# Gated ReLU MLP by Winograd block products with a checked fallback

A Trainium2 kernel in Tile, and a series of changes to it. Each change is traced through the code, then its result is given.

The kernel runs both matrix products in four sets of 1024 tokens, each set split into 2 by 2 blocks and multiplied with seven Winograd products in fp16 operands and fp32 PSUM, except that `Plain` multiplies the first four hidden blocks of set 0 directly. `Block` and `Plain` build the gated activation into `g`, 16 blocks of 128 hidden units per set, and `mm2_stream` multiplies `g` by `w2` and stores the output. `manual_schedule` names all five engines, so each one issues in the order of the code, where `SLOT` and `PERIOD` place block `jb`'s product at `jb * PERIOD` plus its slot; Tile adds the waits between engines and gives out the PSUM slots of `psx`, `psy` and `psw`. Block sums of `x` and `g` come from DVE and Pool, and those of `w2` from accumulating DMAs. Square sums of the inputs in `st` decide whether the general path repeats the work in float32r.

## The reference

~~~python
import numpy as np
def setup_inputs():
    batch, seq, dim, hidden = 16, 256, 512, 2048
    return {
        "x": np.random.randn(batch, seq, dim).astype(np.float32),
        "w1": np.random.randn(dim, hidden * 2).astype(np.float32),
        "w2": np.random.randn(hidden, dim).astype(np.float32),
    }
def reference(x: np.ndarray, w1: np.ndarray, w2: np.ndarray) -> np.ndarray:
    h = x @ w1
    gate, value = np.split(h, 2, axis=-1)
    h = np.maximum(gate, 0) * value
    return (h @ w2).astype(np.float32)
import numpy as _np_drawn
_drawn = setup_inputs
def setup_inputs():
    _np_drawn.random.seed(210056761)
    return _drawn()
~~~

## The kernel

This version passes the check below.

~~~python
from contextlib import ExitStack
import concourse.bass as bass
import concourse.tile as tile
from concourse import bass_utils, mybir
from concourse._compat import with_exitstack
from concourse.masks import make_identity
dt = mybir.dt
F32, F32R, F16 = dt.float32, dt.float32r, dt.float16
ADD, SUB = mybir.AluOpType.add, mybir.AluOpType.subtract
MAX, MULT = mybir.AluOpType.max, mybir.AluOpType.mult
LE, GE, LT, ABS_MAX = (getattr(mybir.AluOpType, n) for n in ("is_le", "is_ge", "is_lt", "abs_max"))
COPY, SQUARE = mybir.ActivationFunctionType.Copy, mybir.ActivationFunctionType.Square
ENG = mybir.EngineType
P = 128
TH = 512
PERIOD = 7
NWARM = 8
NFILL = 2
NPLAIN = 4
HIGH, LOW = 512.0, 32.0
GS = 2.0 ** -19
SLOT = {"P1": 0, "P5": 1, "P2": 3, "P6": 4, "P3": 5, "P7": 9, "P4": 13}
HALF = 256
NHC = 8
@with_exitstack
def kernel_body(ctx: ExitStack, tc: tile.TileContext, x, w1, w2, out):
    nc = tc.nc
    x2 = x.flatten_outer_dims()
    out2 = out.flatten_outer_dims()
    flagpool = ctx.enter_context(tc.tile_pool(name="flagpool", bufs=1))
    flag = flagpool.tile([1, 1], dt.int32, name="flag")
    with ExitStack() as fast:
        unfit = fast_way(fast, tc, x2, w1, w2, out2, flag)
    with tc.If(unfit > 0, label="general"):
        with ExitStack() as general:
            general_way(general, tc, x2, w1, w2, out2)
def general_way(ctx, tc, x2, w1, w2, out2):
    nc = tc.nc
    T, D = x2.shape
    H, DO = w2.shape
    NK, NH = D // P, H // P
    wp = ctx.enter_context(tc.tile_pool(name="g_w", bufs=1))
    xp = ctx.enter_context(tc.tile_pool(name="g_x", bufs=2))
    ps = ctx.enter_context(tc.tile_pool(name="g_ps", bufs=2, space=bass.MemoryType.PSUM))
    ident = wp.tile([P, P], F32, name="g_ident")
    make_identity(nc, ident)
    w1_sb = wp.tile([P, NK, 2 * H], F32R, name="g_w1")
    w2_sb = wp.tile([P, NH, DO], F32R, name="g_w2")
    for k in range(NK):
        for j in range(0, 2 * H, 1024):
            t = xp.tile([P, 1024], F32, name="g_t", tag="g_t")
            nc.sync.dma_start(out=t, in_=w1[k * P:(k + 1) * P, j:j + 1024])
            nc.vector.tensor_copy(out=w1_sb[:, k, j:j + 1024], in_=t)
    for h in range(NH):
        t = xp.tile([P, DO], F32, name="g_t", tag="g_t")
        nc.sync.dma_start(out=t, in_=w2[h * P:(h + 1) * P, :])
        nc.vector.tensor_copy(out=w2_sb[:, h], in_=t)
    for c in range(T // TH):
        xt = xp.tile([P, NK, TH], F32R, name="g_xt", tag="g_xt")
        for b in range(TH // P):
            t = xp.tile([P, D], F32, name="g_t", tag="g_t")
            nc.sync.dma_start(out=t, in_=x2[c * TH + b * P:c * TH + (b + 1) * P, :])
            for k in range(NK):
                p = ps.tile([P, TH], F32, name="g_p", tag="g_p")
                nc.tensor.transpose(p[:, :P], t[:, k * P:(k + 1) * P], ident)
                nc.vector.tensor_copy(out=xt[:, k, b * P:(b + 1) * P], in_=p[:, :P])
        g = xp.tile([P, NH, TH], F32R, name="g_g", tag="g_g", bufs=1)
        for h in range(NH):
            gate = ps.tile([P, TH], F32, name="g_p", tag="g_p")
            value = ps.tile([P, TH], F32, name="g_q", tag="g_q")
            for p, j in ((gate, h * P), (value, H + h * P)):
                for k in range(NK):
                    nc.tensor.matmul(p, w1_sb[:, k, j:j + P], xt[:, k, :], start=k == 0, stop=k == NK - 1)
            v = xp.tile([P, TH], F32, name="g_v", tag="g_v")
            nc.vector.tensor_copy(out=v, in_=value)
            nc.vector.scalar_tensor_tensor(out=g[:, h], in0=gate, scalar=0.0, in1=v, op0=MAX, op1=MULT)
        for b in range(TH // P):
            p = ps.tile([P, TH], F32, name="g_p", tag="g_p")
            for h in range(NH):
                nc.tensor.matmul(p[:, :DO], g[:, h, b * P:(b + 1) * P], w2_sb[:, h], start=h == 0, stop=h == NH - 1)
            o = xp.tile([P, DO], F32, name="g_o", tag="g_o")
            nc.vector.tensor_copy(out=o, in_=p[:, :DO])
            nc.sync.dma_start(out=out2[c * TH + b * P:c * TH + (b + 1) * P, :], in_=o)
def fast_way(ctx, tc, x2, w1, w2, out2, flag):
    nc = tc.nc
    T, D = x2.shape
    _, J = w1.shape
    H, DO = w2.shape
    SET = 2 * TH
    NS = T // SET
    NJ = H // P
    NP = NJ // 2
    NB = TH // P
    ctx.enter_context(tc.manual_schedule(engines={ENG.PE, ENG.DVE, ENG.Activation, ENG.Pool, ENG.SP}))
    wpool = ctx.enter_context(tc.tile_pool(name="wpool", bufs=1))
    xpool = ctx.enter_context(tc.tile_pool(name="xpool", bufs=1))
    gpool = ctx.enter_context(tc.tile_pool(name="gpool", bufs=1))
    tmp = ctx.enter_context(tc.tile_pool(name="tmp", bufs=4))
    dpool = ctx.enter_context(tc.tile_pool(name="dpool", bufs=1, space=bass.MemoryType.DRAM))
    psx = ctx.enter_context(tc.tile_pool(name="psx", bufs=3, space=bass.MemoryType.PSUM))
    psy = ctx.enter_context(tc.tile_pool(name="psy", bufs=3, space=bass.MemoryType.PSUM))
    psw = ctx.enter_context(tc.tile_pool(name="psw", bufs=2, space=bass.MemoryType.PSUM))
    w1_v = w1.rearrange("(e p) (g j) -> p e g j", p=P, g=2)
    w2_v = w2.rearrange("(hc p) n -> p hc n", p=P)
    x_v = x2.rearrange("(s b p) d -> s p b d", p=P, b=2 * NB)
    out_v = out2.rearrange("(s h b p) n -> s h b p n", p=P, b=NB, h=2)
    CHUNKS = ((0, 2), (2, 2), (4, 2), (6, 2), (8, 4), (12, 4))
    place = {jb + i: (c, i) for c, (jb, n) in enumerate(CHUNKS) for i in range(n)}
    wr = [wpool.tile([P, 4, 2, n * P], F16, name=f"wr{c}") for c, (_, n) in enumerate(CHUNKS)]
    wt = [wpool.tile([P, 4, 2, n * P], F16, name=f"wt{c}") for c, (_, n) in enumerate(CHUNKS)]
    w2_h = [wpool.tile([P, NJ, HALF], F16, name=f"w2_{i}") for i in range(2)]
    v_12 = wpool.tile([P, NJ, HALF], F16, name="v_12")
    v_t = {n: wpool.tile([P, NHC, HALF], F16, name=f"v_{n}") for n in ("T1", "T4")}
    v_t.update(T3=v_12[:, :NHC], T2=v_12[:, NHC:])
    x16 = {s: dpool.tile([SET, D], F16, name=f"x16_{s}") for s in range(1, NS)}
    NX = 2 * 2 * NB * NS
    NW = NX + 2 * NP
    st = wpool.tile([P, NW + NJ // 2], F32, name="st")
    def W(name, jb, n=1):
        c, i = place[jb]
        raw = {"B11": (0, 0), "B21": (2, 0), "B12": (0, 1), "B22": (2, 1)}
        js = slice(i * P, (i + n) * P)
        if name in raw:
            e, g = raw[name]
            return wr[c][:, e:e + 2, g, js]
        return wt[c][:, int(name[1]) - 1, :, js]
    V = {f"B{k + 1}{n + 1}": w2_h[n][:, k * NHC:(k + 1) * NHC] for k in range(2) for n in range(2)}
    V.update(v_t)
    TURNS = (("T1", "B12", "B11", ADD), ("T2", "B22", "T1", ADD), ("T3", "B22", "B12", ADD), ("T4", "B21", "T2", ADD))
    def w1_ops(eng, jb, n):
        for t in TURNS:
            w1_one(eng, jb, n, *t)
    def w1_one(eng, jb, n, m, a, b, o):
        eng.tensor_tensor(W(m, jb, n), W(a, jb, n), W(b, jb, n), op=o)
    def add_w2(m, v):
        nc.gpsimd.dma_start(out=V[m], in_=V[v], accum_op=ADD)
    warm = tmp.tile([P, 2, TH], F32, name="warm", tag="tmp")
    warm_b = warm.rearrange("p a t -> p (a t)").bitcast(F16)
    nc.vector.memset(warm[:, 0, :HALF], 0.0)
    ident = {t: wpool.tile([P, P], t, name=f"ident{k}") for k, t in enumerate((F32, F16))}
    gate = wpool.tile([P, 1], F32, name="gate")
    def idle(n):
        for _ in range(n):
            t = psy.tile([P, TH], F32, name="Y", tag="Y")
            nc.tensor.matmul(t, warm_b[:, :P], warm_b[:, :TH], start=True, stop=True)
    def x_tiles():
        o = {f"A{h}": xpool.tile([P, 4, TH], F16, name=f"x_A{h}") for h in (1, 2)}
        for h in (1, 2):
            for k in (1, 2):
                o[f"A{h}{k}"] = o[f"A{h}"][:, 2 * k - 2:2 * k]
        for n in ("S1", "S2", "S3", "S4"):
            o[n] = xpool.tile([P, 2, TH], F16, name=f"x_{n}")
        return o
    SUMS = (("S1", "A21", "A22", SUB), ("S2", "S1", "A11", SUB), ("S4", "A12", "S2", ADD), ("S3", "A11", "A21", SUB))
    def look(t, at, of):
        sq = tmp.tile([P, 1024], F16, name="sq", tag="sq", bufs=1)
        sq = sq[:, :of] if len(t.shape) == 2 else sq[:, :of].rearrange("p (a b) -> p a b", a=t.shape[1])
        nc.scalar.activation(sq, t, SQUARE, scale=(P / of) ** 0.5, accum_out=st[:, at:at + 1])
    WX = {"P1": ("B11", "A11"), "P2": ("B21", "A12"), "P3": ("B22", "S4"), "P4": ("T4", "A22"),
          "P5": ("T1", "S1"), "P6": ("T2", "S2"), "P7": ("T3", "S3")}
    class Block:
        def __init__(self, xo, g, jb):
            self.xo, self.g, self.jb = xo, g, jb
        def mm(self, name, ps, fresh):
            wn, xn = WX[name]
            for b in range(2):
                nc.tensor.matmul(ps, W(wn, self.jb)[:, b], self.xo[xn][:, b, :],
                                 start=fresh and b == 0, stop=b == 1, skip_group_check=True)
        def P1(self):
            self.X = psx.tile([P, TH], F32, name="X", tag="X")
            self.mm("P1", self.X, True)
            self.Y = psy.tile([P, TH], F32, name="Y", tag="Y")
            nc.scalar.copy(out=self.Y, in_=self.X)
        def P5(self):
            self.W = psw.tile([P, TH], F32, name="W", tag="W")
            self.mm("P5", self.W, True)
            pu = tmp.tile([P, 2, TH], F32, name="pu", tag="tmp")
            self.p5, self.u2 = pu[:, 0], pu[:, 1]
            nc.scalar.activation(self.p5, self.W, COPY, scale=GS)
        def P2(self):
            self.mm("P2", self.X, False)
        def P6(self):
            self.mm("P6", self.Y, False)
            nc.scalar.activation(self.u2, self.Y, COPY, scale=-GS)
        def P3(self):
            self.mm("P3", self.W, False)
            cc = tmp.tile([P, 2, TH], F32, name="cc", tag="tmp")
            self.c12, self.c22 = cc[:, 0], cc[:, 1]
            nc.vector.scalar_tensor_tensor(out=self.c12, in0=self.W, scalar=GS, in1=self.u2, op0=MULT, op1=ADD)
            nc.vector.scalar_tensor_tensor(out=self.g[:, self.jb, :TH], in0=self.X, scalar=0.0,
                                           in1=self.c12, op0=MAX, op1=MULT)
        def P7(self):
            self.mm("P7", self.Y, False)
            nc.vector.scalar_tensor_tensor(out=self.c22, in0=self.Y, scalar=-GS, in1=self.p5, op0=MULT, op1=ADD)
        def P4(self):
            self.mm("P4", self.Y, False)
        def finish(self):
            nc.vector.scalar_tensor_tensor(out=self.g[:, self.jb, TH:], in0=self.Y, scalar=0.0,
                                           in1=self.c22, op0=MAX, op1=MULT)
    class Plain:
        def __init__(self, g, jb):
            self.g, self.jb = g, jb
        def open_x(self):
            self.X = psx.tile([P, TH], F32, name="X", tag="X")
        def open_w(self):
            self.W = psw.tile([P, TH], F32, name="W", tag="W")
        def mm(self, side, a, q, n=1):
            ts = slice(q * 256, (q + n) * 256)
            ps = self.W if side else self.X
            for e in range(4):
                name = (("B11", "B21"), ("B12", "B22"))[side][e // 2]
                nc.tensor.matmul(ps[:, ts], W(name, self.jb)[:, e % 2], a[:, e, ts], start=e == 0, stop=e == 3,
                                 skip_group_check=True)
        def close(self, h):
            v = tmp.tile([P, 2, TH], F32, name="v", tag="tmp")[:, 0]
            nc.scalar.activation(v, self.W, COPY, scale=GS)
            nc.vector.scalar_tensor_tensor(out=self.g[:, self.jb, h * TH:(h + 1) * TH], in0=self.X, scalar=0.0,
                                           in1=v, op0=MAX, op1=MULT)
    def g_ops(g, gs):
        q = {"A11": g[:, :NHC, :TH], "A12": g[:, NHC:, :TH], "A21": g[:, :NHC, TH:], "A22": g[:, NHC:, TH:]}
        return {**q, **gs}
    def g_sum(eng, go, n, h0, h1):
        for m, i0, i1, op in SUMS:
            if m == n:
                eng.tensor_tensor(go[n][:, h0:h1], go[i0][:, h0:h1], go[i1][:, h0:h1], op=op)
    BESIDE = {}
    def mm2_stream(s, go):
        last = s == NS - 1
        S = {}
        def mm(name, b, ps, fresh):
            vn, gn = WX[name]
            for k in range(NHC):
                nc.tensor.matmul(ps, go[gn][:, k, b * P:(b + 1) * P], V[vn][:, k, :], start=fresh and k == 0,
                                 stop=k == NHC - 1, skip_group_check=True)
                if k < NHC - 1:
                    yield
        def take(pool, nm):
            return pool.tile([P, TH], F32, name=nm, tag=nm)[:, :HALF]
        def step(name, b):
            d = S.setdefault(b, {})
            if name == "P1":
                d["X"] = take(psx, "X")
                yield from mm("P1", b, d["X"], True)
                d["Y"] = take(psy, "Y")
                nc.scalar.copy(out=d["Y"], in_=d["X"])
            elif name == "P5":
                d["W"] = take(psw, "W")
                yield from mm("P5", b, d["W"], True)
                t = tmp.tile([P, 2, TH], F32, name="pv", tag="tmp")
                d["pu"], d["o2"] = t[:, 0].rearrange("p (a n) -> p a n", a=2), t[:, 1]
                nc.scalar.activation(d["pu"][:, 0], d["W"], COPY, scale=1 / GS)
            elif name == "P2":
                yield from mm("P2", b, d["X"], False)
                d["o1"] = tmp.tile([P, DO], F32, name="o", tag="o", bufs=4)
                nc.scalar.activation(d["o1"][:, :HALF], d["X"], COPY, scale=1 / GS)
            elif name == "P6":
                yield from mm("P6", b, d["Y"], False)
                nc.scalar.activation(d["pu"][:, 1], d["Y"], COPY, scale=-1 / GS)
            elif name == "P3":
                yield from mm("P3", b, d["W"], False)
                nc.vector.scalar_tensor_tensor(out=d["o1"][:, HALF:], in0=d["W"], scalar=1 / GS, in1=d["pu"][:, 1],
                                               op0=MULT, op1=ADD)
                nc.sync.dma_start(out=out_v[s, 0, b], in_=d["o1"])
            elif name == "P7":
                yield from mm("P7", b, d["Y"], False)
                nc.vector.scalar_tensor_tensor(out=d["o2"][:, HALF:], in0=d["Y"], scalar=-1 / GS, in1=d["pu"][:, 0],
                                               op0=MULT, op1=ADD)
                if last and b == NB - 1:
                    nc.sync.dma_start(out=out_v[s, 1, b, :, HALF:], in_=d["o2"][:, HALF:])
            else:
                yield from mm("P4", b, d["Y"], False)
                nc.scalar.activation(d["o2"][:, :HALF], d["Y"], COPY, scale=1 / GS)
                if last and b == NB - 1:
                    nc.scalar.dma_start(out=out_v[s, 1, b, :, :HALF], in_=d["o2"][:, :HALF])
                else:
                    nc.sync.dma_start(out=out_v[s, 1, b], in_=d["o2"])
            yield
        order = [("P1", 0), ("P1", 1), ("P1", 2), ("P2", 0), ("P2", 1), ("P2", 2)]
        order += [(n, b) for n in ("P5", "P6", "P3", "P7", "P4") for b in (0, 1)]
        order += [("P1", 3), ("P5", 2), ("P2", 3), ("P5", 3)]
        order += [(n, b) for n in ("P6", "P3", "P7", "P4") for b in (2, 3)]
        for i, (n, b) in enumerate(order):
            for f in BESIDE.get((s, i), ()):
                f()
            yield from step(n, b)
    MM2 = 7 * NB * NHC
    def advance(stream, n):
        for _ in range(n):
            if stream is None or next(stream, 0) == 0:
                return
    def fetch_w1(c, g):
        jb, n = CHUNKS[c]
        nc.gpsimd.dma_start(out=wr[c][:, :, g], in_=w1_v[:, :, g, jb * P:(jb + n) * P])
    def fetch_w2(i):
        ks, n = slice(i // 2 * NHC, i // 2 * NHC + NHC), i % 2
        nc.gpsimd.dma_start(out=w2_h[n][:, ks], in_=w2_v[:, ks, n * HALF:(n + 1) * HALF])
    def cast_x(s):
        nc.gpsimd.dma_start(out=x16[s], in_=x2[s * SET:(s + 1) * SET, :])
    def g_tiles():
        g = gpool.tile([P, NJ, SET], F16, name="g")
        gs = {n: gpool.tile([P, NHC, TH], F16, name=f"g_{n}") for n in ("S1", "S2", "S3", "S4")}
        return g, g_ops(g, gs)
    g, go = g_tiles()
    xf = go["S1"].rearrange("p a t -> p (a t)").bitcast(F32).rearrange("p (b d) -> p b d", b=NB)
    xh = go["S2"][:, :NB]
    wl = g[:, NJ - 4:].rearrange("p a t -> p (a t)").bitcast(F32).rearrange("p (e g j) -> p e g j", e=4, g=2)
    def turn_pair(o, b0):
        for b in (b0, b0 + 1):
            ps = psw.tile([P, 4, P], F32, name="W", tag="W")
            for e in range(4):
                nc.tensor.transpose(ps[:, e], xf[:, b, e * P:(e + 1) * P], ident[F32])
            copy = nc.scalar.copy if b % 2 else nc.vector.tensor_copy
            copy(out=o["A1"][:, :, b * P:(b + 1) * P], in_=ps)
    def turn_half(o, b0, copy):
        ps = psx.tile([P, 4, 2, P], F16, name="X", tag="X")
        for b in range(2):
            for e in range(4):
                nc.tensor.transpose(ps[:, e, b], xh[:, b0 + b, e * P:(e + 1) * P], ident[F16])
        copy(out=o["A2"][:, :, b0 * P:(b0 + 2) * P], in_=ps.rearrange("p e b t -> p e (b t)"))
    def turn_by_dma(s, o, h):
        for k in range(2):
            nc.sync.dma_start_transpose(out=o[f"A{h + 1}{k + 1}"], in_=x16[s][h * TH:(h + 1) * TH, k * 256:k * 256 + 256])
    def cast_w(g_):
        nc.scalar.copy(out=wr[0][:, :2, g_], in_=wl[:, :2, g_])
        nc.vector.tensor_copy(out=wr[0][:, 2:, g_], in_=wl[:, 2:, g_])
    rows = {}
    def fetch_rows(s, q):
        rows[s, q] = xpool.tile([P, 2, D], F16, name=f"xn{q % 2}")
        nc.sync.dma_start(out=rows[s, q], in_=x16[s][q * 256:(q + 1) * 256].rearrange("(b p) d -> p b d", p=P))
    def look_x(s, i):
        b = i // 2
        t = rows[s, b // 2][:, b % 2] if s else (xf, xh)[b // NB][:, b % NB]
        look(t[:, i % 2 * 256:i % 2 * 256 + 256], 4 * NB * s + i, 256)
    for i in range(2):
        nc.sync.dma_start(out=xf[:, 2 * i:2 * i + 2], in_=x_v[0, :, 2 * i:2 * i + 2])
        nc.sync.dma_start(out=wl[:, :, i], in_=w1_v[:, :, i, :2 * P])
    for t in ident.values():
        make_identity(nc, t)
    nc.gpsimd.tensor_copy(out=gate, in_=xf[:, 0, :1])
    fetch_w1(1, 0)
    fetch_w1(1, 1)
    for b in (0, 2):
        nc.gpsimd.dma_start(out=xh[:, b:b + 2], in_=x_v[0, :, NB + b:NB + b + 2])
    for c in range(2, len(CHUNKS)):
        for g_ in range(2):
            fetch_w1(c, g_)
    xo = x_tiles()
    plain = [Plain(g, jb) for jb in range(NPLAIN)]
    lead = Block(xo, g, NPLAIN)
    idle(NWARM)
    cast_w(0)
    turn_pair(xo, 0)
    idle(NFILL)
    plain[0].open_x()
    plain[1].open_x()
    for p in plain[:2]:
        p.mm(0, xo["A1"], 0)
    turn_pair(xo, 2)
    cast_w(1)
    for p in plain[:2]:
        p.mm(0, xo["A1"], 1)
    for p in plain[:2]:
        p.open_w()
        p.mm(1, xo["A1"], 0, 2)
        p.close(0)
    for p in plain[2:]:
        p.open_x()
        p.open_w()
        p.mm(0, xo["A1"], 0, 2)
        p.mm(1, xo["A1"], 0, 2)
        p.close(0)
        if p is plain[2]:
            turn_half(xo, 0, nc.vector.tensor_copy)
    turn_half(xo, 2, nc.scalar.copy)
    sums = list(SUMS)
    def x_sum(o):
        n, i0, i1, op = sums.pop(0)
        nc.vector.tensor_tensor(o[n], o[i0], o[i1], op=op)
    for p in plain:
        p.open_x()
        p.open_w()
        if p is plain[0]:
            for q in range(2):
                p.mm(0, xo["A2"], q)
                p.mm(1, xo["A2"], q)
        else:
            p.mm(0, xo["A2"], 0, 2)
            if p is plain[-1]:
                lead.P1()
            p.mm(1, xo["A2"], 0, 2)
        x_sum(xo)
        if p is not plain[-1]:
            p.close(1)
        look_x(0, p.jb)
    def look_w1(i):
        c, o = place[i // 2 * 2]
        look(wr[c][:, :, i % 2, o * P:(o + 2) * P], NX + i, 1024)
    def look_w2(i):
        look(w2_h[i % 2][:, i // 2 * 4:i // 2 * 4 + 4].rearrange("p h n -> p (h n)"), NW + i, 1024)
    def judge():
        n = st.shape[1]
        ok = wpool.tile([P, n], F32, name="ok")
        fit = wpool.tile([P, 2], F16, name="fit")
        nc.vector.tensor_scalar(out=ok, in0=st, scalar1=HIGH, scalar2=None, op0=LE)
        nc.vector.scalar_tensor_tensor(out=ok, in0=st, scalar=LOW, in1=ok, op0=GE, op1=MULT)
        nc.vector.memset(fit, 1.0)
        with nc.allow_low_precision("whole numbers below 2048"):
            nc.vector.tensor_reduce(out=fit[:, :1], in_=ok, axis=mybir.AxisListType.X, op=ADD)
        BESIDE[NS - 1, 12] = [lambda: count(fit, P * n)]
    def count(fit, n):
        ps = psw.tile([P, TH], F32, name="W", tag="W")
        nc.tensor.matmul(ps[:1, :1], fit[:, :1], fit[:, 1:], start=True, stop=True)
        BESIDE[NS - 1, 14] = [lambda: nc.vector.tensor_scalar(out=flag, in0=ps[:1, :1], scalar1=n - 0.5, scalar2=None,
                                                             op0=LT)]
    LOOKS = {}
    for s in range(NS):
        for i in range(4 * NB):
            if s or i >= NPLAIN:
                LOOKS[s, i] = [lambda s=s, i=i: look_x(s, i)]
    LOOKS[0, NPLAIN].insert(0, lambda: plain[-1].close(1))
    for s in range(NS - 1):
        for i in range(8):
            f = (lambda i=i + 8 * s: look_w1(i)) if s < 2 else (lambda i=i: look_w2(i))
            BESIDE[s, 7 + 2 * i] = [f]
    BESIDE[NS - 1, 6] = [judge]
    verdict = []
    BESIDE[NS - 1, 20] = [lambda: tc.mark_branch_hint_location(
        "general", engines=[ENG.PE, ENG.SP, ENG.Activation, ENG.DVE, ENG.Pool])]
    BESIDE[NS - 1, 18] = [lambda: verdict.append(nc.values_load(
        flag[0:1, 0:1], min_val=0, max_val=1, skip_runtime_bounds_check_because="a comparison wrote it"))]
    prev = None
    TAIL = 8
    BY_DVE = 2
    for s in range(NS):
        if s:
            g, go = g_tiles()
        first = NPLAIN if s == 0 else 0
        blocks = {jb: Block(xo, g, jb) for jb in range(first, NJ)}
        if s == 0:
            blocks[first] = lead
        plan = {jb * PERIOD + at: (jb, n) for jb in blocks for n, at in SLOT.items() if (s, jb, n) != (0, first, "P1")}
        last = NJ * PERIOD
        stream = mm2_stream(s, go)
        if s == 0:
            w1_ops(nc.gpsimd, 4, 2)
            fetch_w2(0)
            fetch_w2(1)
            w1_ops(nc.gpsimd, 6, 2)
            fetch_w2(2)
            fetch_w2(3)
            w1_ops(nc.gpsimd, 8, 2)
            w1_ops(nc.gpsimd, 10, 2)
            for to, v in ((V["T1"], V["B11"]), (v_12, w2_h[1]), (V["T4"], V["B21"])):
                nc.sync.dma_start(out=to, in_=v)
            for t in TURNS:
                w1_one(nc.gpsimd, 12, 4, *t)
                if t[0] == "T2":
                    add_w2("T1", "B12")
            add_w2("T3", "B22")
            add_w2("T2", "T1")
            cast_x(1)
        for at in range(first * PERIOD, last + PERIOD):
            if at in plan:
                jb, n = plan[at]
                if n == "P1" and s and jb in (4, 8):
                    fetch_rows(s, 1 + jb // 4)
                if n == "P2" and s == 0 and jb in (11, 13, 15):
                    h = jb - 11
                    if h == 4:
                        add_w2("T4", "T2")
                    for m in ("S1", "S3")[:2 - h // 4]:
                        g_sum(nc.gpsimd, go, m, h, h + 2)
                getattr(blocks[jb], n)()
                ended = jb - (n == "P7") if n == "P7" or (n, jb) == ("P4", NJ - 1) else -1
                if ended in blocks:
                    blocks[ended].finish()
                if n == "P5":
                    for f in LOOKS.get((s, jb), ()):
                        f()
                if ended >= 0 and s:
                    if ended < NHC:
                        g_sum(nc.gpsimd, go, "S3", ended, ended + 1)
                        if s == 1 and ended in (1, 4):
                            cast_x(2 + ended // 4)
                    elif ended < NJ - BY_DVE:
                        for m in ("S1", "S2", "S4"):
                            g_sum(nc.gpsimd, go, m, ended - NHC, ended - NHC + 1)
            elif at >= last:
                advance(stream, 4)
            else:
                advance(prev, 4)
        if s == 0:
            g_sum(nc.vector, go, "S1", 6, 8)
            for m in ("S2", "S4"):
                for h in (0, NHC // 2):
                    g_sum(nc.vector, go, m, h, h + NHC // 2)
            g_sum(nc.vector, go, "S3", NHC // 2, NHC)
        else:
            for m in ("S1", "S2", "S4"):
                g_sum(nc.vector, go, m, NHC - BY_DVE, NHC)
        done = 20
        if s + 1 < NS:
            xo = x_tiles()
            for h in range(2):
                turn_by_dma(s + 1, xo, h)
            for q in range(2):
                fetch_rows(s + 1, q)
            advance(stream, 100)
            sums = list(SUMS)
            for _ in SUMS:
                x_sum(xo)
            if s == 0:
                w1_ops(nc.vector, 0, 2)
                w1_ops(nc.vector, 2, 2)
            advance(stream, MM2 - TAIL - 100 - done)
        else:
            advance(stream, MM2)
        prev = stream
    return verdict[0]
_INS = ['x', 'w1', 'w2']
_OUTS = [((16, 256, 512), 'float32')]
def kernel(**inputs):
    import numpy as _np
    import concourse.bacc as _bacc
    import concourse.tile as _tile
    from concourse import mybir as _mybir
    from concourse.bass_utils import run_bass_kernel_spmd as _run
    nc = _bacc.Bacc("TRN2", target_bir_lowering=False, num_devices=1)
    arrays, args = {}, []
    for name in _INS:
        a = _np.ascontiguousarray(inputs[name])
        if a.dtype.kind in "iu":
            a = a.astype(_np.int64)
        arrays[f"in_{name}_dram"] = a
        args.append(nc.dram_tensor(f"in_{name}_dram", a.shape, _mybir.dt.from_np(a.dtype), kind="ExternalInput").ap())
    for i, (shape, dtype) in enumerate(_OUTS):
        dt = _mybir.dt.from_np(_np.dtype(dtype))
        args.append(nc.dram_tensor(f"out_{i}_dram", shape, dt, kind="ExternalOutput").ap())
    with _tile.TileContext(nc) as tc:
        kernel_body(tc, *args)
    r = _run(nc, [arrays], core_ids=[0])
    got = tuple(r.results[0][f"out_{i}_dram"] for i in range(len(_OUTS)))
    return got[0]
~~~

## The check

Each version is built for the chip and then run in the instruction-level simulator with its race detector on. The run must end, and the outputs must be finite and agree with the reference within bounds. A version can fail by a data race (a PSUM bank conflict among them), a semaphore race, a deadlock, NaN or inf, wrong values, a read of memory that it has not written, or a refusal by the build. The simulator fills memory that was never written with NaN and refuses most reads of bytes that still belong to an earlier tile. Tile gives a tile its slot at its first write; tiles of one tag take their slots in the order in which the code first writes them, while other ready work may be reordered; a deadlock over slots is found when the kernel is built.

## Change 1, to the kernel above

~~~diff
--- before.py
+++ after.py
@@ -346,7 +346,6 @@
             fetch_w1(c, g_)
     xo = x_tiles()
     plain = [Plain(g, jb) for jb in range(NPLAIN)]
-    lead = Block(xo, g, NPLAIN)
     idle(NWARM)
     cast_w(0)
     turn_pair(xo, 0)
@@ -355,13 +354,14 @@
     plain[1].open_x()
     for p in plain[:2]:
         p.mm(0, xo["A1"], 0)
+    cast_w(1)
     turn_pair(xo, 2)
-    cast_w(1)
+    for p in plain[:2]:
+        p.open_w()
+        p.mm(1, xo["A1"], 0)
     for p in plain[:2]:
         p.mm(0, xo["A1"], 1)
-    for p in plain[:2]:
-        p.open_w()
-        p.mm(1, xo["A1"], 0, 2)
+        p.mm(1, xo["A1"], 1)
         p.close(0)
     for p in plain[2:]:
         p.open_x()
@@ -385,8 +385,6 @@
                 p.mm(1, xo["A2"], q)
         else:
             p.mm(0, xo["A2"], 0, 2)
-            if p is plain[-1]:
-                lead.P1()
             p.mm(1, xo["A2"], 0, 2)
         x_sum(xo)
         if p is not plain[-1]:
@@ -436,9 +434,7 @@
             g, go = g_tiles()
         first = NPLAIN if s == 0 else 0
         blocks = {jb: Block(xo, g, jb) for jb in range(first, NJ)}
-        if s == 0:
-            blocks[first] = lead
-        plan = {jb * PERIOD + at: (jb, n) for jb in blocks for n, at in SLOT.items() if (s, jb, n) != (0, first, "P1")}
+        plan = {jb * PERIOD + at: (jb, n) for jb in blocks for n, at in SLOT.items()}
         last = NJ * PERIOD
         stream = mm2_stream(s, go)
         if s == 0:
@@ -456,7 +452,7 @@
                 w1_one(nc.gpsimd, 12, 4, *t)
                 if t[0] == "T2":
                     add_w2("T1", "B12")
-            add_w2("T3", "B22")
+                    add_w2("T3", "B22")
             add_w2("T2", "T1")
             cast_x(1)
         for at in range(first * PERIOD, last + PERIOD):
@@ -464,7 +460,7 @@
                 jb, n = plan[at]
                 if n == "P1" and s and jb in (4, 8):
                     fetch_rows(s, 1 + jb // 4)
-                if n == "P2" and s == 0 and jb in (11, 13, 15):
+                if n == "P1" and s == 0 and jb in (11, 13, 15):
                     h = jb - 11
                     if h == 4:
                         add_w2("T4", "T2")
~~~

The change drops the early `lead.P1()`, splits the first two `Plain` value products into halves, issues `add_w2("T3", "B22")` earlier, and moves three Pool `g_sum` groups from P2 to P1. Two things are to be checked: whether `v_12` holds its copy before that accumulate runs, and whether `finish()` has written every block of `g` that `g_sum` reads at P1 of blocks 11, 13 and 15.

The loop over `((V["T1"], V["B11"]), (v_12, w2_h[1]), (V["T4"], V["B21"]))` issues the copy into `v_12` before `for t in TURNS` starts. `V["T3"]` is `v_12[:, :NHC]`, bytes which that copy writes, so Tile makes the accumulate wait for the copy's completion. Its source `B22` is `w2_h[1][:, NHC:]`, filled by `fetch_w2(3)`. This place holds.

P1 of block 11 stands at 11 * 7 = 77, with `h` 0. `g_sum` for `S1` reads `A21` and `A22` at 0:2, and `A22` is `g[:, NHC:, TH:]`, so the second halves of blocks 8 and 9 are read. Only `finish()` writes them; `wl` lies over blocks 12 to 15. `finish()` runs for block `jb - 1` when P7 of `jb` is issued at 7 * jb + 9: block 8 at 72, block 9 at 79.

At 77 nothing has written `g[:, 9, TH:]`, and the write at 79 is ordered behind the read. Block 13 repeats the fault at 91, and block 15 at 105 reads bytes of block 13 that still hold `wl`, so 77 is met first: Pool reads `g` half unwritten.

Verdict: it reads memory that it has not written, or goes out of bounds.

Result: the version read memory that it had not written, or went out of bounds.

~~~text
RuntimeError: Attempt to read data for sbuf tensor g_110 (id: 29) accessed memory that's partially uninitialized
~~~

## Change 2, to the kernel above

This one passes the check and is taken as given; some later changes start from it.

~~~diff
--- before.py
+++ after.py
@@ -14,8 +14,8 @@
 P = 128
 TH = 512
 PERIOD = 7
-NWARM = 8
-NFILL = 2
+NWARM = 7
+NFILL = 4
 NPLAIN = 4
 HIGH, LOW = 512.0, 32.0
 GS = 2.0 ** -19
@@ -31,7 +31,7 @@
     flag = flagpool.tile([1, 1], dt.int32, name="flag")
     with ExitStack() as fast:
         unfit = fast_way(fast, tc, x2, w1, w2, out2, flag)
-    with tc.If(unfit > 0, label="general"):
+    with tc.If(unfit > 0, preferred_fallthrough_block=False):
         with ExitStack() as general:
             general_way(general, tc, x2, w1, w2, out2)
 def general_way(ctx, tc, x2, w1, w2, out2):
~~~

## Change 3, on top of change 2

~~~diff
--- before.py
+++ after.py
@@ -194,7 +194,6 @@
             nc.vector.scalar_tensor_tensor(out=self.c22, in0=self.Y, scalar=-GS, in1=self.p5, op0=MULT, op1=ADD)
         def P4(self):
             self.mm("P4", self.Y, False)
-        def finish(self):
             nc.vector.scalar_tensor_tensor(out=self.g[:, self.jb, TH:], in0=self.Y, scalar=0.0,
                                            in1=self.c22, op0=MAX, op1=MULT)
     class Plain:
@@ -346,7 +345,6 @@
             fetch_w1(c, g_)
     xo = x_tiles()
     plain = [Plain(g, jb) for jb in range(NPLAIN)]
-    lead = Block(xo, g, NPLAIN)
     idle(NWARM)
     cast_w(0)
     turn_pair(xo, 0)
@@ -355,13 +353,14 @@
     plain[1].open_x()
     for p in plain[:2]:
         p.mm(0, xo["A1"], 0)
+    cast_w(1)
     turn_pair(xo, 2)
-    cast_w(1)
+    for p in plain[:2]:
+        p.open_w()
+        p.mm(1, xo["A1"], 0)
     for p in plain[:2]:
         p.mm(0, xo["A1"], 1)
-    for p in plain[:2]:
-        p.open_w()
-        p.mm(1, xo["A1"], 0, 2)
+        p.mm(1, xo["A1"], 1)
         p.close(0)
     for p in plain[2:]:
         p.open_x()
@@ -385,8 +384,6 @@
                 p.mm(1, xo["A2"], q)
         else:
             p.mm(0, xo["A2"], 0, 2)
-            if p is plain[-1]:
-                lead.P1()
             p.mm(1, xo["A2"], 0, 2)
         x_sum(xo)
         if p is not plain[-1]:
@@ -436,9 +433,7 @@
             g, go = g_tiles()
         first = NPLAIN if s == 0 else 0
         blocks = {jb: Block(xo, g, jb) for jb in range(first, NJ)}
-        if s == 0:
-            blocks[first] = lead
-        plan = {jb * PERIOD + at: (jb, n) for jb in blocks for n, at in SLOT.items() if (s, jb, n) != (0, first, "P1")}
+        plan = {jb * PERIOD + at: (jb, n) for jb in blocks for n, at in SLOT.items()}
         last = NJ * PERIOD
         stream = mm2_stream(s, go)
         if s == 0:
@@ -456,7 +451,7 @@
                 w1_one(nc.gpsimd, 12, 4, *t)
                 if t[0] == "T2":
                     add_w2("T1", "B12")
-            add_w2("T3", "B22")
+                    add_w2("T3", "B22")
             add_w2("T2", "T1")
             cast_x(1)
         for at in range(first * PERIOD, last + PERIOD):
@@ -464,27 +459,24 @@
                 jb, n = plan[at]
                 if n == "P1" and s and jb in (4, 8):
                     fetch_rows(s, 1 + jb // 4)
-                if n == "P2" and s == 0 and jb in (11, 13, 15):
+                if n == "P1" and s == 0 and jb in (11, 13, 15):
                     h = jb - 11
                     if h == 4:
                         add_w2("T4", "T2")
                     for m in ("S1", "S3")[:2 - h // 4]:
                         g_sum(nc.gpsimd, go, m, h, h + 2)
                 getattr(blocks[jb], n)()
-                ended = jb - (n == "P7") if n == "P7" or (n, jb) == ("P4", NJ - 1) else -1
-                if ended in blocks:
-                    blocks[ended].finish()
                 if n == "P5":
                     for f in LOOKS.get((s, jb), ()):
                         f()
-                if ended >= 0 and s:
-                    if ended < NHC:
-                        g_sum(nc.gpsimd, go, "S3", ended, ended + 1)
-                        if s == 1 and ended in (1, 4):
-                            cast_x(2 + ended // 4)
-                    elif ended < NJ - BY_DVE:
+                if n == "P4" and s:
+                    if jb < NHC:
+                        g_sum(nc.gpsimd, go, "S3", jb, jb + 1)
+                        if s == 1 and jb in (1, 4):
+                            cast_x(2 + jb // 4)
+                    elif jb < NJ - BY_DVE:
                         for m in ("S1", "S2", "S4"):
-                            g_sum(nc.gpsimd, go, m, ended - NHC, ended - NHC + 1)
+                            g_sum(nc.gpsimd, go, m, jb - NHC, jb - NHC + 1)
             elif at >= last:
                 advance(stream, 4)
             else:
~~~

The change folds `finish()` into `P4`, drops `lead`, splits the first `Plain` value products, issues `add_w2("T3", "B22")` earlier, and rekeys `g_sum` calls to P1 or P4. Two things are to be checked: whether `P4` of every block that `g_sum` reads at P1 of blocks 11, 13 and 15 is issued earlier, and whether `c22` is written before `P4` reads it.

`P4` of block `jb` stands at 7 * jb + 13 and now ends with the write of `self.g[:, self.jb, TH:]`. P1 of blocks 11, 13 and 15 stands at 77, 91 and 105. There `S1` reads `A22` of blocks 8 and 9, 10 and 11, 12 and 13. `P4` of 9, 11 and 13 is issued at 76, 90 and 104, one position earlier each time. The `A21` halves come from blocks 0 to 5, and `S3` reads blocks 0 to 3, all closed long before. Every read has its writer ahead of it.

`c22` is written by DVE in `P7` at 7 * jb + 9, four positions before DVE reads it in `P4`. That `P7` instruction also reads `Y`, and Tile holds `P4`'s matmuls until the read is done. `Y` now lives from 0 to 13, so at most two blocks share the three `psy` slots.

In later sets the sums at `P4` of `jb` read block `jb` and, from 8 up, `jb - NHC`, both complete. Without `lead`, `plan` holds P1 of block 4 at 28, ahead of its other products.

Verdict: it passes the check.

Result: the version passed the check.

## Change 4, on top of change 2

~~~diff
--- before.py
+++ after.py
@@ -346,7 +346,6 @@
             fetch_w1(c, g_)
     xo = x_tiles()
     plain = [Plain(g, jb) for jb in range(NPLAIN)]
-    lead = Block(xo, g, NPLAIN)
     idle(NWARM)
     cast_w(0)
     turn_pair(xo, 0)
@@ -355,13 +354,14 @@
     plain[1].open_x()
     for p in plain[:2]:
         p.mm(0, xo["A1"], 0)
+    cast_w(1)
     turn_pair(xo, 2)
-    cast_w(1)
+    for p in plain[:2]:
+        p.open_w()
+        p.mm(1, xo["A1"], 0)
     for p in plain[:2]:
         p.mm(0, xo["A1"], 1)
-    for p in plain[:2]:
-        p.open_w()
-        p.mm(1, xo["A1"], 0, 2)
+        p.mm(1, xo["A1"], 1)
         p.close(0)
     for p in plain[2:]:
         p.open_x()
@@ -385,8 +385,6 @@
                 p.mm(1, xo["A2"], q)
         else:
             p.mm(0, xo["A2"], 0, 2)
-            if p is plain[-1]:
-                lead.P1()
             p.mm(1, xo["A2"], 0, 2)
         x_sum(xo)
         if p is not plain[-1]:
@@ -436,9 +434,7 @@
             g, go = g_tiles()
         first = NPLAIN if s == 0 else 0
         blocks = {jb: Block(xo, g, jb) for jb in range(first, NJ)}
-        if s == 0:
-            blocks[first] = lead
-        plan = {jb * PERIOD + at: (jb, n) for jb in blocks for n, at in SLOT.items() if (s, jb, n) != (0, first, "P1")}
+        plan = {jb * PERIOD + at: (jb, n) for jb in blocks for n, at in SLOT.items()}
         last = NJ * PERIOD
         stream = mm2_stream(s, go)
         if s == 0:
@@ -456,7 +452,7 @@
                 w1_one(nc.gpsimd, 12, 4, *t)
                 if t[0] == "T2":
                     add_w2("T1", "B12")
-            add_w2("T3", "B22")
+                    add_w2("T3", "B22")
             add_w2("T2", "T1")
             cast_x(1)
         for at in range(first * PERIOD, last + PERIOD):
~~~

The change drops the early `lead.P1()`, puts `cast_w(1)` before `turn_pair(xo, 2)`, computes the first two `Plain` value products in halves, and issues `add_w2("T3", "B22")` earlier. Two things are to be checked: whether the first half of each `W` keeps its sums when the second half starts in the same bank, and whether `v_12` and `B22` are complete before the accumulate reads them.

A `W` tile is 512 fp32 columns, one 2 KiB bank. `p.mm(1, xo["A1"], 0)` runs four matmuls into columns 0:256 and ends its group at `e == 3`. `p.mm(1, xo["A1"], 1)` then starts in columns 256:512. The Trainium skill, "PSUM — Partial Sum Buffer", states that such a start clears the written-bits of the whole bank and leaves the data. No later matmul addresses columns 0:256 before `close(0)` reads the tile, so the first sums stay. `plain[0]` and `plain[1]` hold one of the two `psw` slots each, and the operands come from `cast_w(1)` and both `turn_pair` calls above.

`V["T3"]` is `v_12[:, :NHC]`, written by the `nc.sync` copy of `w2_h[1]` issued above `for t in TURNS`. `V["B22"]` is `w2_h[1][:, NHC:]`, filled by `fetch_w2(3)` still earlier. Tile makes the accumulate wait for both completions. The accumulate into `T2` touches `v_12[:, NHC:]`, other bytes.

Without `lead`, P1 of block 4 is in `plan` at 28, before its P5 at 29 and P2 at 31.

Verdict: it passes the check.

Result: the version passed the check.

## Change 5, on top of change 3

~~~diff
--- before.py
+++ after.py
@@ -14,8 +14,8 @@
 P = 128
 TH = 512
 PERIOD = 7
-NWARM = 7
-NFILL = 4
+NWARM = 8
+NFILL = 2
 NPLAIN = 4
 HIGH, LOW = 512.0, 32.0
 GS = 2.0 ** -19
@@ -31,7 +31,7 @@
     flag = flagpool.tile([1, 1], dt.int32, name="flag")
     with ExitStack() as fast:
         unfit = fast_way(fast, tc, x2, w1, w2, out2, flag)
-    with tc.If(unfit > 0, preferred_fallthrough_block=False):
+    with tc.If(unfit > 0, label="general"):
         with ExitStack() as general:
             general_way(general, tc, x2, w1, w2, out2)
 def general_way(ctx, tc, x2, w1, w2, out2):
@@ -151,7 +151,7 @@
         for n in ("S1", "S2", "S3", "S4"):
             o[n] = xpool.tile([P, 2, TH], F16, name=f"x_{n}")
         return o
-    SUMS = (("S1", "A21", "A22", SUB), ("S2", "S1", "A11", SUB), ("S4", "A12", "S2", ADD), ("S3", "A11", "A21", SUB))
+    SUMS = (("S1", "A21", "A22", ADD), ("S2", "S1", "A11", SUB), ("S4", "A12", "S2", SUB), ("S3", "A11", "A21", SUB))
     def look(t, at, of):
         sq = tmp.tile([P, 1024], F16, name="sq", tag="sq", bufs=1)
         sq = sq[:, :of] if len(t.shape) == 2 else sq[:, :of].rearrange("p (a b) -> p a b", a=t.shape[1])
@@ -181,7 +181,7 @@
             self.mm("P2", self.X, False)
         def P6(self):
             self.mm("P6", self.Y, False)
-            nc.scalar.activation(self.u2, self.Y, COPY, scale=-GS)
+            nc.scalar.activation(self.u2, self.Y, COPY, scale=GS)
         def P3(self):
             self.mm("P3", self.W, False)
             cc = tmp.tile([P, 2, TH], F32, name="cc", tag="tmp")
@@ -191,7 +191,7 @@
                                            in1=self.c12, op0=MAX, op1=MULT)
         def P7(self):
             self.mm("P7", self.Y, False)
-            nc.vector.scalar_tensor_tensor(out=self.c22, in0=self.Y, scalar=-GS, in1=self.p5, op0=MULT, op1=ADD)
+            nc.vector.scalar_tensor_tensor(out=self.c22, in0=self.Y, scalar=GS, in1=self.p5, op0=MULT, op1=ADD)
         def P4(self):
             self.mm("P4", self.Y, False)
             nc.vector.scalar_tensor_tensor(out=self.g[:, self.jb, TH:], in0=self.Y, scalar=0.0,
~~~

The change flips the operators of `S1` and `S4` in `SUMS`, makes the scales in `Block.P6` and `Block.P7` positive, restores the warm-up counts, and labels `tc.If` again. Two things are to be checked: whether the new `SUMS` and scales combine with the unchanged `TURNS` into the right products, and whether `mm2_stream`, whose `g_sum` shares `SUMS`, is right with its `-1 / GS` scales.

`TURNS` keeps `T1` = B11 + B12, `T2` = B11 + B12 + B22 and `T4` = B21 + `T2`. The new sums are `S1` = A21 + A22, `S2` = A21 + A22 - A11 and `S4` = A12 + A11 - A21 - A22. With both scales positive, `c12` is P5 + P3 + P1 + P6. The terms in A11 give B11 + B22 - `T2` = -B12, where the value half needs +B12. A21 and A22 each keep 2(B11 + B12), tokens of the other half that should cancel. `Y` after `P4` is P1 + P6 + P7 + P4: A21 keeps B11, but A22 keeps `T2` + `T4` = B21 + 2`T2` instead of B21. Both halves of `g` are wrong wherever `Block` writes it.

`mm2_stream` takes the same sums through `g_sum` and keeps `-1 / GS`. For the earlier tokens, its second column half is P5 + P3 - P1 - P6, which exceeds the product by 2(A11 - A21 - A22)B22. The `Y` copied to `d["o2"][:, :HALF]` again carries 2`T2` on A22.

So wrong activations enter a wrong second product, and the later tokens' first 256 output columns receive large foreign terms.

Verdict: it gives wrong values.

Result: the version gave wrong values.

~~~text
output 0 (16, 256, 512): relative error 1.930e+01 (under 2e-2 is asked for); farthest at (10, 227, 161): -2575460.75 for -13406.01953125
~~~
